# A change to a kernel

A Trainium2 kernel in raw Bass. Each change is traced through the code before it is run; then its result is given, and at the end why.

## The inputs

From the reference program:

~~~python
D_MODEL = 1024
BATCH = 1
SEQ = 512
DEPTH = 2
GRID_W = 64
CTX_LEN = 256
HEAD_DIM = 64
N_HEADS_A = 8
N_KV_A = 2
N_HEADS_B = 8
N_KV_B = 2
BRANCH_WIDTH = 512
CONV_K = 3
WINDOW = 128
Q_BLOCK = 128
N_BRANCH = 3
N_EXPERTS = 16
EXPERT_HIDDEN = 1024
CAPACITY_FACTOR = 2
ROPE_BASE = 10000.0
EPS = 1e-6
NEG_INF = -1e30
KV_A = N_KV_A * HEAD_DIM
KV_B = N_KV_B * HEAD_DIM
KV_END = 2 * KV_A + 2 * KV_B
OFF_QA = KV_END
OFF_QB = OFF_QA + N_HEADS_A * HEAD_DIM
OFF_CONV = OFF_QB + N_HEADS_B * HEAD_DIM
OFF_GATE = OFF_CONV + 3 * BRANCH_WIDTH
PROJ_WIDTH = OFF_GATE + N_BRANCH * D_MODEL
DEPTH_2 = 1
A_HEADS = D_MODEL // (2 * HEAD_DIM)
A_KV_HEADS = max(1, A_HEADS // 4)
A_WINDOW = 128
B_HEADS = D_MODEL // (2 * HEAD_DIM)
B_PATTERNS = ((128, 1), (512, 4), (2048, 16))
BLOCK = 128
ROPE_THETA = 10000.0
NEG = -1e30
A_WIDTH = A_HEADS * HEAD_DIM
A_KV_WIDTH = A_KV_HEADS * HEAD_DIM
B_WIDTH = B_HEADS * HEAD_DIM
MIX_WIDTH = A_WIDTH + B_WIDTH
IN_WIDTH = sum(IN_SPLITS)
def setup_inputs(seed=0):
    out = dict(first_inputs(seed))
    for name, value in second_inputs(seed + 1).items():
        if name != "x":
            out[name + "_2"] = value
    return out
def setup_inputs(seed=0):
    import zlib
    import numpy as np
    out = dict(_drawn_inputs(seed))
    spreads = {}
    factors = {'ctx': 3.119,
     'g_mix': 4.549,
     'g_ffn': 5.887,
     'qg_a': 8.0,
     'kg_a': 8.0,
     'qg_b': 8.0,
     'kg_b': 8.0,
     'sink_b': 8.0,
     'norm_gain_2': 2.706,
     'q_norm_a_2': 8.0,
     'k_norm_a_2': 8.0,
     'sinks_a_2': 8.0,
     'q_norm_b_2': 8.0,
     'k_norm_b_2': 8.0}
    for name, (base, spread) in spreads.items():
        noise = np.random.default_rng([zlib.crc32(name.encode()), seed]).standard_normal(out[name].shape)
        drawn = base * np.exp(spread * noise) if base else spread * noise
        out[name] = __import__('jax').numpy.asarray(drawn.astype(out[name].dtype))
    for name, factor in factors.items():
        out[name] = (out[name] * factor).astype(out[name].dtype)
    return out
~~~

## The kernel

This version passes the check below. Parts that the changes do not touch are left out, as marked.

~~~python
from contextlib import ExitStack
import numpy as np
import concourse.bass as bass
from concourse import mybir
F32 = mybir.dt.float32
ALU = mybir.AluOpType
ACT = mybir.ActivationFunctionType
AX = mybir.AxisListType
P = 128
D = 1024
KD = D // P
NX, NC = 512, 256
NT = NX + NC
DEPTH = 2
HD = 64
# ... lines 16 to 20 left out
CX, CC = 2 * NX // E, 2 * NC // E
# ... lines 22 to 24 left out
RING = 6
# ... lines 26 to 36 left out
def constants():
# ... lines 38 to 42 left out
    for f in range(P):
        h = f // HD * HD
        c[h:h + HD, C_HEAD + f] = 1.0
    q, k = np.arange(P)[:, None], np.arange(P)[None, :]
    for n, b in enumerate((2, 2, 1, 0)):
# ... lines 48 to 56 left out
    n4 = HD // 4
# ... lines 58 to 60 left out
    n2 = HD // 2
    inv2 = np.float32(10000.0) ** (-np.arange(n2, dtype=np.float32) / np.float32(n2))
    ang2 = t.astype(np.float32)[:, None] * inv2
    for f in range(P):
        c[f, C_COS:C_COS + NX] = np.cos(ang[:, f % n2])
        c[f, C_SIN:C_SIN + NX] = np.sin(ang[:, f % n2]) * (-1 if f % HD < n2 else 1)
        c[f, C_COS2:C_COS2 + NX] = np.cos(ang2[:, f % n2])
        c[f, C_SIN2:C_SIN2 + NX] = np.sin(ang2[:, f % n2]) * (-1 if f % HD < n2 else 1)
    return c
class Count:
    def __init__(self, sem, keys):
        self.sem, self.at = sem, {k: n + 1 for n, k in enumerate(keys)}
        assert len(self.at) == len(keys)
def program(nc, x, c, ctx_in, c_ctx, w_ada, b_ada, g_mix, g_ffn, w_in, qg_a, kg_a, qg_b, kg_b, sink_b, conv_w,
            w_branch, w_out, w_router, w_e_gate, w_e_up, w_e_down, norm_gain_2, w_in_2, q_norm_a_2, k_norm_a_2,
            sinks_a_2, q_norm_b_2, k_norm_b_2, w_out_2, consts, out):
    with ExitStack() as stack:
        def sb(name, shape):
            return stack.enter_context(nc.sbuf_tensor(name, shape, F32))
        def sem(name):
            return stack.enter_context(nc.semaphore(name))
        ps = stack.enter_context(nc.psum_tensor("ps", [P, 8 * 512], F32))
        ring = sb("ring", [P, RING, 8 * CH])
        xT = sb("xT", [P, KD, NT])
        hT = sb("hT", [P, KD * NT])
        merged = sb("merged", [P, KD * NT])
        qbuf = sb("qbuf", [P, 4 * NT])
        obuf = sb("obuf", [P, 8 * NT])
        kbuf = sb("kbuf", [P, 2 * NT])
# ... lines 90 to 121 left out
        half_rows = nc.dram_tensor("expert_sums_c", (2 * NC, D // 2), F32).ap()
        sums = {"x": nc.dram_tensor("expert_sums_x", (NX, D), F32).ap(), "c": half_rows.rearrange("(t h) f -> t (h f)", h=2)}
        clear = qbuf[:, 0:D]
# ... lines 125 to 134 left out
        turn_terms = [by_tile[:, 4:8, 0:NX]] * 2 + [obuf[:, 4 * NX:8 * NX].rearrange("p (r t) -> p r t", t=NX)]
        rsn = pr[:, 3, 0:NX]
        conv_u = vbuf[:, 2 * D - NX:2 * D + NC]
        turned_band = hT[:].rearrange("p (k t) -> p k t", k=KD)[:, :, NX:NT].rearrange(
# ... lines 139 to 141 left out
        macc = [[vbuf[:, 0:D], vbuf[:, D:2 * D]],
                [kbuf[:, 0:D], pr[:].rearrange("p k t -> p (k t)")[:, 0:D]]]
        ADA_GROUPS = [(m, g) for m in range(DEPTH) for g in range(6) if (m, g) >= (0, 2)]
        rden_t = rs[:, 0:4 * P].rearrange("p (k t) -> p k t", k=4)
        turned = [b[:].rearrange("p (b k a g t) -> p b k a g t", b=2, k=6, a=2, g=2) for b in (merged, hT)]
        h3 = hT[:].rearrange("p (k t) -> p k t", k=KD)
        m3 = merged[:].rearrange("p (k t) -> p k t", k=KD)
        tok = merged[:].rearrange("p (t d) -> p t d", t=6)
        q3 = qbuf[:].rearrange("p (k t) -> p k t", k=4)
        o4 = obuf[:].rearrange("p (b k t) -> p b k t", b=2, k=4)
        k3 = kbuf[:].rearrange("p (k t) -> p k t", k=2)
# ... lines 153 to 156 left out
        q2a = qbuf[:, 0:4 * NX].rearrange("p (k t) -> p k t", k=4)
# ... lines 158 to 161 left out
        k2a = kbuf[:, 0:NX].rearrange("p (k t) -> p k t", k=1)
        v2 = vbuf[:].rearrange("p (t f) -> p t f", t=4)
        xtok = [xT[:, 0:4, NX:NT], xT[:, 4:8, NX:NT], qbuf[:, 4 * NX:4 * NX + D].rearrange("p (c f) -> p c f", f=CH),
                kbuf[:, NX:NX + D].rearrange("p (c f) -> p c f", f=CH)]
        xs3 = hT[:, 0:KD * 3 * P].rearrange("p (k s) -> p k s", k=KD)
        hidT = hT[:, KD * 3 * P:2 * KD * 3 * P].rearrange("p (k s) -> p k s", k=KD)
# ... lines 168 to 173 left out
        token_sums = [tuple(four(qbuf[:, n * D:(n + 1) * D]) for n in range(0)),
                      (h3[:, 0:4, NX:NT], h3[:, 4:8, NX:NT], m3[:, 0:4, NX:NT], four(vbuf[:, 0:D]))]
        weight_sums = [four(b) for b in (kbuf[:, D:D + 512], vbuf[:, 2 * D:2 * D + 512], pr[:].rearrange("p k t -> p (k t)")[:, D:D + 512],
# ... lines 177 to 179 left out
        gaps = [kbuf[:, D:D + 512], vbuf[:, 2 * D:2 * D + 512], sqrs[:, D:D + 512], qbuf[:, D:D + 512]]
        early_places = [obuf[:, 4 * D:6 * D], obuf[:, 2 * D:4 * D], vbuf[:, 0:2 * D]]
        late_places = [gaps, merged[:, 4 * D:6 * D], merged[:, 2 * D:4 * D], flat[:, 0:2 * D], [flat[:, 2 * D:3 * D], sqrs[:, 0:D]]]
        once_places = [[xT[:, 0:4, NX:NT], xT[:, 4:8, NX:NT]], hT[:, 2 * D:4 * D], [kbuf[:, 0:D], qbuf[:, D + 512:2 * D + 512]],
                       hT[:, 4 * D:6 * D], obuf[:, 0:2 * D]]
        places = early_places + late_places + once_places
        EARLY, LATE = len(early_places), len(late_places)
        GAPS, MIDDLE, SCRATCH, IN_XT, IN_KQ = (RING + EARLY + n for n in (0, 2, 4, 5, 7))
        ONCE_AT = (15, 19, 23, 27, 38)
        FIRST_PLACES = (MIDDLE - 1, MIDDLE, RING)
# ... lines 190 to 197 stand in the diff
        ye = obuf[:, 0:3 * D].rearrange("p (g d) -> p g d", g=3)
        gTx = kbuf[:, 0:2 * NX].rearrange("p (g t) -> p g t", g=2)
        gTc = kbuf[:, 2 * NX:2 * NX + NC]
        gates3 = route[:, :].rearrange("p (t e) -> p t e", t=6)
        copies = {"x": prob[:, 0, 0:NX].rearrange("p (t g e) -> p t g e", g=CX // 8, e=E),
                  "c": prob[:, 0, NX:NX + 2 * CC // 8 * E].rearrange("p (t g e) -> p t g e", g=CC // 8, e=E)}
# ... lines 204 to 218 left out
        w_full = [sem(f"weights_landed{i}") for i in range(RING + MORE)]
# ... lines 220 to 228 left out
        def units_first(l, br):
            units = []
            streams = [("x", i) for i in range(NX // P)] + ([("c", i) for i in range(NC // P)] if l == 0 else [])
            for st, i in streams:
                q0, mask = (i * P if st == "x" else NX + i * P), None
                if st == "c":
                    segs, lo, hi, tiles = [(0, NC, NX)], 0, NC, [4, 5]
                elif br == 0:
                    segs, lo, hi, tiles = [(0, NX, 0), (NX, NC, NX)], 0, NT, list(range(6))
                elif i == 0:
                    segs, lo, hi, tiles, mask = [(512, 2 * P, 0), (768, NC, NX)], 512, 1024, [0, 1, 4, 5], 3 * P
                else:
                    n = min(3, NX // P + 1 - i)
                    segs, lo, hi, mask = [(256, NC, NX), (512, n * P, (i - 1) * P)], 256, 512 + n * P, 0
                    tiles = [4, 5] + [i - 1 + m for m in range(n)]
                for g in range(4):
                    units.append(dict(br=br, q0=q0, t=q0 // P, g=g, heads=(g, 4 + g), kj=br,
                                      segs=segs, lo=lo, hi=hi, tiles=tiles, mask=mask, vcols=(0, HD)))
            return units
        def units_second(br):
            units = []
            for i in range(NX // P):
                a = max(0, i - 1) if br == 0 else 0
                n = (i - a + 1) * P
                for g in range(4):
                    heads = (g, 4 + g) if br == 0 else (2 * g, 2 * g + 1)
                    units.append(dict(br=br, q0=i * P, t=i, g=g, heads=heads, kj=0 if br == 0 else g, segs=[(0, n, a * P)],
                                      lo=0, hi=n, tiles=list(range(a, i + 1)),
                                      mask=M_BAND + 2 * P - n if br == 0 else M_DIL + 4 * P - n,
                                      vcols=(0, HD) if br == 0 else (P + heads[0] * HD, P + heads[1] * HD)))
# ... lines 259 to 264 left out
        def side_steps(l):
            steps, late = [], []
# ... lines 267 to 271 left out
            for m in range(4):
                for w in ("conv_c", "conv_x"):
                    for a in range(2 - l):
                        steps += [late + [("side", l, w, m, a, 0)]] + [[("side", l, w, m, a, q)] for q in range(1, (4, 2)[a])]
                        steps[-1].append((w, l, m, a))
                        late = [("conv_taps", l, m, a)] if w == "conv_x" else []
            return steps + [late]
        def last_rot(l, br):
            return ("rot", l, "qb3" if br else "qa3")
        def attention_order(l):
            units = UNITS[l]
            n, behind = len(units), TURN_BEHIND[l]
            order, side = [], side_steps(l)
            for s in range(n + 2 + behind):
                p = s - behind
                banks = (len(units[p]["tiles"]) + 1) // 2 if 0 <= p < n else 0
                if s < n:
                    order.append(("S", l, s))
                if p % 4 == 3 and 3 <= p < n:
                    order.append(("Q", l, p // 4))
                if banks:
                    order.append(("T", l, p, 0))
                if side:
                    order += side.pop(0)
                if s < n:
                    order.append(("E", l, s))
                    if s % 4 == 3 and (l, units[s]["br"]) in SINK:
                        order.append(("K", l, s // 4))
                if banks > 1:
                    order.append(("T", l, p, 1))
                if p % 4 == 0 and p >= 4:
                    order.append(("R", l, p // 4 - 1))
                if p >= 2:
                    h, part = (p - 2) // 2, p % 2
                    if h < n // 2:
                        order.append(("V", l, h, part))
                        if part and h % 2:
                            order.append(("O", l, h // 2))
                if banks > 2:
                    order.append(("T", l, p, 2))
            assert not side
            return order
        def pipelined(l, jobs):
            tiles = [j[1:] for j in jobs if j[0] == "qk"]
            order, waiting, made = [], [], 0
            for j in jobs:
                order.append(j)
                for stages in waiting:
                    order += stages.pop(0)
                waiting = [stages for stages in waiting if stages]
                if j[0] != "qk":
                    continue
                made += 1
                if made % 4 == 0 or made == len(tiles):
                    n = (made - 1) // 4
                    quad = tiles[4 * n:made]
                    sums = [("hs", l, n), ("inv", l, n), ("spread", l, n)]
                    normed = [("nrm",) + t for t in quad] + [("swap", l, n)]
# ... lines 330 to 341 stand in the diff
                return jobs
            def long(j):
                return {"hsum": 0, "wsum": 0, "gate2": 2}.get(j[0], 1)
            assert not any(j[0] in SHORT for j in jobs)
            groups = [(m, g) for m in range(DEPTH) for g in range(6) if (m, g) >= (0, 2)]
            todo = [("acc",) + group + (q,) for group in groups for q in range(4)]
            count, passed, share = len(todo), 0, sum(map(long, jobs)) - 4
            order, due = [], []
            for j in jobs:
                order.append(j)
                passed += long(j)
                while due and due[0][0] <= passed:
                    order.append(due.pop(0)[1])
                while todo and (count - len(todo)) * share < passed * count:
                    k = todo.pop(0)
                    order.append(k)
                    if k[3] == 3:
                        due += [(passed + 2, ("rsum",) + k[1:3]), (passed + 3, ("adag",) + k[1:3])]
            assert not todo
            return order + [k for _, k in due]
        def tail_first():
# ... lines 363 to 372 left out
            jobs = [("rb", 0), x_job(0), ("rr", 0), c_job(0), x_job(1), x_logits(0), c_job(1), x_job(2), x_logits(1), c_logits(0)]
            for d in range(3, KD):
                jobs += [x_job(d), x_logits(d - 1)]
            jobs += [c_logits(1), x_logits(KD - 1), ("ss", 0, "x"), ("lt", 0, "x"), ("tok", 0, 0), ("tok", 0, 1), ("affT", 0, "x")]
            jobs += picks("x", 0, 2) + [c_job(2)] + picks("x", 2, 3) + [c_job(3), c_logits(2), ("tok", 0, 2)]
            jobs += picks("x", 3, 5) + [c_job(4), c_logits(3), ("tok", 0, 3)] + picks("x", 5, 7) + [c_job(5)] + picks("x", 7, 8)
            jobs += [("rep", 0, "x"), c_logits(4), c_job(6), ("chosen", 0, "x"), c_logits(5), c_job(7), c_logits(6), c_logits(7)]
            jobs += [("ss", 0, "c"), ("lt", 0, "c"), ("tok", 0, 4), ("tok", 0, 5), ("affT", 0, "c")]
            return jobs + picks("c", 0, CC // 8) + [("rep", 0, "c")]
        def tail_second():
            jobs = [("rb", 1), ("wout", 1, 0, "x"), ("rr", 1)]
            for d in range(1, KD):
                jobs += [("wout", 1, d, "x"), ("lg", 1, d - 1, "x")]
            jobs += [("lg", 1, KD - 1, "x"), ("ss", 1, "x"), ("lt", 1, "x"), ("tok", 1, 0), ("tok", 1, 1), ("affT", 1, "x")]
            jobs += [("tok", 1, 2), ("tok", 1, 3)] + [("pick", 1, "x", it) for it in range(CX // 8)]
            return jobs + [("rep", 1, "x"), ("chosen", 1, "x")]
        def plan_layer(l):
            first = [("qk", l, "ka"), ("qk", l, "kb")] + [("qk", l, f"{w}{j}") for w in ("qa", "qb") for j in range(4)]
            if l == 1:
                first = first[2:4] + first[0:2] + first[4:]
            first += [("v", l, 0), ("v", l, 1)]
# ... lines 394 to 398 left out
                dense[3:3] = [("wsum",) + pairs[0]]
                dense[2:2] = [("hsum", l)]
            for at, p in enumerate(pairs):
                dense += [("gate2",) + p] + [("wsum",) + q for q in pairs[at + 1:at + 2]]
                dense += [("branch", l, p[1], 2 * p[2] + m) for m in range(2)]
            first, late = pipelined(l, first)
# ... lines 405 to 413 stand in the diff
        def plan_second():
            first = list(RAW) + [("v", 2, 0)] + [("qk", 2, f"qa{j}") for j in range(2, 4)]
            first += [("qk", 2, f"kb{j}") for j in range(4)] + [("qk", 2, f"qb{j}") for j in range(4)]
            first += [("v", 2, 1), ("v", 2, 2)] + [("silg", 2, d) for d in range(4)]
            return pipelined(2, first)[0] + attention_order(2) + [("wt", 2, m, t) for m in range(4) for t in range(NX // P)]
        SEVEN = ("p1", "p6", "p5", "p7", "p2", "p4", "p3")
        PLAN = {0: plan_layer(0), 1: plan_layer(1), 2: plan_second()}
        PH = [(0, "mix"), (1, "mix"), (2, "mix")]
        STREAMS = [(0, "x"), (0, "c"), (1, "x")]
# ... lines 423 to 425 left out
        def of(*kinds):
            return [j for j in every if j[0] in kinds]
# ... lines 428 to 435 left out
        acc_ready = event("squares_added", STREAMS)
# ... lines 437 to 445 left out
        hs_of = {n: [j for j in PLAN[n] if j[0] == "hs"] for n in range(3)}
        rms_ready = event("root_ready", [("norm", 0, "mix")] + hs_of[0] + [("ss", 0, "x"), ("ss", 0, "c"), ("norm", 1, "mix", 0), ("norm", 1, "mix", NX)]
                          + hs_of[1] + [("ss", 1, "x"), ("norm", 2, "mix")] + hs_of[2])
        hs_number = {j: n for m in range(3) for n, j in enumerate(hs_of[m])}
        qsq_ready = event("head_square_ready", of("qk"))
        inverted = event("head_roots_inverted", of("hs"))
        qn_ready = event("head_normed", of("nrm"))
        q_ready = event("head_rotated", of("rot"))
        s_spread = sem("head_roots_spread")
        s_swapped = sem("head_halves_swapped")
        quads, quad_of, place_of = {}, {}, {}
        for n in range(3):
            tiles = [j[1:] for j in PLAN[n] if j[0] == "qk"]
            for at, t in enumerate(tiles):
                quad_of[t], place_of[t] = ("hs", n, at // 4), at % 4
                quads.setdefault(("hs", n, at // 4), []).append(t)
        def kinds(quad):
# ... lines 463 to 469 stand in the diff
            return out
        swap_at, spread_at, before_quad = {}, {}, {}
# ... lines 472 to 480 stand in the diff
        oc_ready = event("conv_ready", of("conv_b"))
        s_ready = event("scores_copied", [j + (a,) for j in of("S") for a in range(2)])
        p_ready = event("exp_ready", [j + (a,) for j in of("E") for a in range(2)])
        sd_ready = event("sink_shifted", of("K"))
        sx_ready = event("sink_exp_ready", of("K"))
# ... lines 486 to 494 left out
        for l in range(DEPTH):
            dense_jobs = [j for j in PLAN[l] if j[0] in ("gate2", "branch")]
            last = [None, None]
            for j in dense_jobs:
                if j[0] == "gate2":
                    before_pair[j[1:]] = tuple(last)
                last["gate2 branch".split().index(j[0])] = j
# ... lines 502 to 522 left out
        s_clear, s_zeroed = sem("zero_rows_set"), sem("expert_sums_zeroed")
# ... lines 524 to 527 left out
        job = {}
# ... lines 529 to 532 left out
        def first_pieces(i):
# ... lines 534 to 544 left out
            else:
                for n, u in enumerate((12, 13, 14, 17)):
                    put(u, ("back", i, 2 * n), ("back", i, 2 * n + 1))
                for n, u in enumerate((18, 19)):
# ... lines 549 to 566 left out
        for i in range(ROUNDS):
            for u in range(AHEAD if i == 0 else 0, 4 * len(HALF_ORDER)):
                pieces = first_pieces(i).get(u, [])
# ... lines 570 to 575 left out
                for n, part in enumerate((1, "c") if by_pair else (0, 1, "c")):
# ... lines 577 to 581 left out
        def first_of(*kinds):
            return [p for p in FIRST_PIECES if p[0] in kinds]
# ... lines 584 to 595 left out
        def first_bank(p):
            return SIDE_BANK[FIRST_PIECES.index(p) % 2]
        def side_pieces(i):
# ... lines 599 to 605 left out
            else:
                for d, r in enumerate((20, 22, 24, 26, 28, 30, 34, 38)):
# ... lines 608 to 614 left out
        for i in range(ROUNDS):
            pieces_at = side_pieces(i)
            if i == 0:
                pieces_at.update({d - 1: [("in", 0, d)] for d in range(1, KD)})
            for r in range(len(WEIGHT_ORDER) * KD):
                PAIR_STEPS += [("piece", p) for p in pieces_at.get(r, [])]
# ... lines 621 to 640 left out
        LOOPC = {}
# ... lines 642 to 647 left out
        second_first = {}
# ... lines 649 to 685 left out
        def paired(w, lo, jj):
            hs = [2 * jj, 4 + 2 * jj, 2 * jj + 1, 5 + 2 * jj]
            return [((slice(None), 8, slice(None), slice(n * HD, (n + 1) * HD)), cols(w, lo + h * HD, HD))
                    for n, h in enumerate(hs)]
        def by_heads(w, lo, n, k):
            return [((slice(a * HD, (a + 1) * HD), k, slice(0, 4), slice(0, n)),
                     w[a * 4 * HD:(a + 1) * 4 * HD, lo:lo + n].rearrange("(g d) f -> d g f", d=HD)) for a in range(2)]
# ... lines 693 to 697 left out
        assert len(LAST_FIRST) == RLEN
        def first_chunk(i, *key):
            return LOOPC[0] + i * RLEN + (LAST_FIRST if i + 1 == ROUNDS else ROUND).index(key)
        SPLIT = (IN_XT, IN_KQ, SCRATCH)
        def expert_dst(l, s, e):
            place = ring[:, s, :] if s < RING else places[s - RING]
            if l == 0:
                return place[:, e * 1024:(e + 1) * 1024].rearrange("p (k f) -> p k f", k=2)
            return place[e] if s in SPLIT or s == GAPS else place
        def by_expert(s):
            return expert_dst(1, s, 0).rearrange("p (e f) -> p e f", e=2)
        def second_weights(s, j, h):
            if s == GAPS:
# ... lines 711 to 715 left out
        def expert_loads(l, i, r, s):
# ... lines 717 to 726 left out
            if s == GAPS:
# ... lines 728 to 732 left out
        def chunk_of(j):
            kind, l, t = j[0], j[1], j[2]
            if kind == "qk":
                n = int(t[2:] or 0)
                if t[0] == "k" and l < 2:
                    return ("kv", l, "ab".index(t[1])), 0
# ... lines 739 to 790 left out
        for n, jobs in enumerate((FIRST + PLAN[0], PLAN[1], PLAN[2])):
            for j in jobs:
# ... lines 793 to 795 left out
            if n < DEPTH:
                LOOPC[n] = len(chunks)
                for i in range(ROUNDS):
                    for r in range(RLEN):
                        s = second_place(i * RLEN + r) if n else first_place(i)
                        if n and s >= RING:
                            second_first.setdefault(s, len(chunks))
                        add_chunk(("expert", n, i, r), expert_loads(n, QUAD * i, r, s), s)
        def load_params(eng, l):
# ... lines 805 to 816 left out
            for n, g in enumerate((qg_a, kg_a, qg_b, kg_b)):
                for r in range(2):
                    param(prob[PQK + n:PQK + n + 1, l, r * HD:(r + 1) * HD], g[l:l + 1, :])
            param(sinks[:, l, :], sink_b[l].partition_broadcast(P))
            if l == 1:
                rows(PEXTRA, norm_gain_2[0])
                for n, g in enumerate((q_norm_a_2, k_norm_a_2, q_norm_b_2, k_norm_b_2)):
                    for r in range(2):
                        param(prob[PEXTRA + 8 + n:PEXTRA + 9 + n, 1, r * HD:(r + 1) * HD], g)
# ... lines 826 to 829 left out
        def summed(quad):
            wide = [r for r, t in enumerate(quads[quad]) if width(*t) == NT]
            return [(slice(0, 32 * len(quads[quad])), 0, NX)] + ([(slice(32 * wide[0], 32 * (wide[-1] + 1)), NX, NT)] if wide else [])
        def halves(w):
            return [(0, 512)] + ([(512, w)] if w > 512 else [])
        def qk_dest(l, name):
            if l < 2:
                return {"ka": k3[:, 0, :], "kb": k3[:, 1, :]}.get(name) if name[0] == "k" else o4[:, "ab".index(name[1]), int(name[2]), :]
# ... lines 838 to 845 stand in the diff
                group = k3 if name[0] == "k" else obuf[:].rearrange("p (k t) -> p k t", k=8)
                m += "ab".index(name[1]) * (1 if name[0] == "k" else 4)
            else:
                group = {"ka": k2a, "qa": q2a, "kb": k2b, "qb": q2b}[name[:2]]
            return group[:, m:m + n, 0:NX]
        def gain_col(l, name):
            n = ("qa", "ka", "qb", "kb").index(name[:2])
            return pv[:, l, PQK + n:PQK + n + 1] if l < 2 else pv[:, 1, PEXTRA + 8 + n:PEXTRA + 9 + n]
        def attn_bufs(l, br):
            if l < 2:
                return o4[:, br], k3, lambda t, c0: v4[:, br, t, c0:c0 + HD]
            return (q2a, q2b)[br], (k2a, k2b)[br], lambda t, c0: v2[:, t, c0:c0 + HD]
# ... lines 858 to 870 left out
        def turned_to(j):
            l, p, b = j[1:]
            n = min(2, len(UNITS[l][p]["tiles"]) - 2 * b)
            to = exps_of(l, p)[:, p // 2 % 2, 2 * b:2 * b + n, :, p % 2, :]
            at = TBANK[bank_of[j]]
            return to, ps[:, at:at + n * 256].rearrange("p (k a t) -> p k a t", k=n, a=2)
# ... lines 877 to 880 left out
        o_number = {j[1:]: n for n, j in enumerate(of("O"))}
# ... lines 882 to 885 left out
        def _(pe):
# ... lines 887 to 901 left out
            def begin(key, slot=None):
# ... lines 903 to 910 left out
                job[key] = [slot, n, None]
# ... lines 912 to 914 left out
            def part(mm, key):
                slot = job[key][0]
                parts[slot] += 1
                mm.then_inc(full[slot], 1)
                job[key][2] = parts[slot]
# ... lines 920 to 949 left out
            def seven_products(j):
# ... lines 951 to 961 left out
                def times(name, bank, lhs, rhs, first):
                    for k in range(4):
                        mm = pe.matmul(ps[:, bank:bank + HALF], lhs[:, k, :], rhs[:, k, :],
                                       start=first and k == 0, stop=k == 3, skip_group_check=not first)
# ... lines 966 to 991 left out
            def run(j):
                kind, l = j[0], j[1]
                if kind == "side":
# ... lines 995 to 1005 left out
                    if k == KD - 1:
                        part(mm, key)
                        chunk_end[cn] = (full[SIDE], job[key][2])
# ... lines 1009 to 1018 left out
                elif kind == "wt":
# ... lines 1020 to 1028 left out
                    chunk_end[cn] = (full[job[j][0]], job[j][2])
                elif kind in ("conv_c", "conv_x", "hsum", "wsum") or kind == "silg" and j in job:
                    pass
                elif kind == "gate2":
                    seven_products(j)
                elif kind in ("qk", "conv_b", "gate", "silg", "branch", "wout"):
# ... lines 1035 to 1038 left out
                    if kind == "branch":
# ... lines 1040 to 1044 left out
                        product(j, None, w, q3 if br == 2 else o4[:, br], wd, 4)
# ... lines 1046 to 1055 left out
                    chunk_end[cn] = (full[job[j][0]], job[j][2])
                elif kind == "v":
                    ck, m = chunk_of(j)
                    cn, slot = weights(ck)
                    n, nt = (P, 6) if l < 2 else (P, 4) if j[2] == 0 else (CH, 4)
                    if j == ("v", 2, 0):
# ... lines 1062 to 1067 stand in the diff
                    part(mm, j)
                    chunk_end[cn] = (full[job[j][0]], job[j][2])
                elif kind == "adf":
                    g, q = j[2:]
                    if q == 0:
                        pe.wait_ge(sil_ready, 1)
# ... lines 1074 to 1103 left out
                elif kind == "rsum":
                    need(acc_used, ("acc",) + j[1:] + (3,))
                    b = begin(j)
                    for w in range(2):
                        for r in range(4):
                            mm = pe.matmul(ps[32 * r:32 * (r + 1), b + w * CH:b + (w + 1) * CH], ones[:, 0:32],
                                           macc[ADA_GROUPS.index(j[1:]) % 2][w][:, r * CH:(r + 1) * CH], start=True, stop=True, tile_position=(0, 32 * r))
# ... lines 1111 to 1133 left out
                elif kind == "lg":
# ... lines 1135 to 1141 left out
                    mm = pe.matmul(ps[0:E, BANK[slot]:BANK[slot] + e - a], wrs[:, "xc".index(st), d, :], xT[:, d, a:e],
# ... lines 1143 to 1145 left out
                elif kind == "ss":
                    t0, t1 = TILES_OF[j[2]]
                    need(acc_ready, j[1:])
# ... lines 1149 to 1173 left out
                    for t in range(t0, t1):
                        o = b + (t - t0) * P
                        mm = pe.transpose(ps[0:GROUPS[j[2]] * E, o:o + P], copies[j[2]][:, t - t0].rearrange("p g e -> p (g e)"), ident)
                    part(mm, j)
                elif kind == "chosen":
                    need(picked, j[1:])
# ... lines 1180 to 1185 stand in the diff
                    need(qsq_ready, ("qk",) + quads[j][-1])
                    b = begin(j, HEAD_SUMS)
                    for a, e in halves(NT):
                        for r, t in enumerate(quads[j]):
                            if width(*t) >= e:
                                mm = pe.matmul(ps[32 * r:32 * (r + 1), b + a:b + e], con[:, C_HEAD + HD - 16:C_HEAD + HD + 16],
                                               squares[r][:, a:e], start=True, stop=True, tile_position=(0, 32 * r))
                    part(mm, j)
                elif kind in ("inv", "spread", "nrm", "swap", "rot"):
                    pass
                elif kind == "S":
                    u = UNITS[l][j[2]]
                    q, k, _ = attn_bufs(l, u["br"])
                    if first_of_branch(l, j[2]):
                        need(q_ready, last_rot(l, u["br"]))
                    b = [begin(j + (a,), a) for a in range(2)]
                    for n, (c0, w, k0) in enumerate(u["segs"]):
                        for a in range(2):
                            r = slice(a * HD, (a + 1) * HD)
# ... lines 1205 to 1208 left out
                elif kind == "T":
# ... lines 1210 to 1213 left out
                    for n, m in enumerate(range(2 * j[3], min(2 * j[3] + 2, len(u["tiles"])))):
# ... lines 1215 to 1224 left out
                elif kind == "V":
                    h, late = j[2:]
                    u = UNITS[l][2 * h]
                    v = attn_bufs(l, u["br"])[2]
                    if first_of_branch(l, 2 * h) and not late:
# ... lines 1230 to 1232 left out
                    if not late:
# ... lines 1234 to 1241 left out
                    tiles, own = u["tiles"], (l, u["br"]) == (2, 1)
                    steps = [(g, m, a) for g in (range(2) if own else (None,)) for m in range(len(tiles)) for a in range(2)]
                    cut = len(steps) // 4 * 2 or 1
                    for g, m, a in steps[cut:] if late else steps[:cut]:
                        r = slice(a * HD, (a + 1) * HD)
# ... lines 1247 to 1250 left out
                        mm = pe.matmul(out_, v(tiles[m], col), exp_, start=m == 0, stop=m == len(tiles) - 1,
                                       tile_position=(0, a * HD))
                    mm.then_inc(pv_done.sem, 1)
            def experts_first():
                for slot in (HEAD_SUMS, SIDE):
                    pe.wait_ge(free[slot], used[slot])
                def piece(p):
                    kind, i, n = p
                    at = FIRST_PIECES.index(p)
# ... lines 1260 to 1320 left out
                for step in FIRST_STEPS:
# ... lines 1322 to 1333 left out
                    b = SET[HALF_ORDER.index((w, half)) % 2]
# ... lines 1335 to 1396 left out
            def experts_second():
                keep_clock(pair_bank("eg", 0, 0), 4)
                def piece(p):
# ... lines 1400 to 1407 left out
                    at = PIECES.index(p)
# ... lines 1409 to 1436 left out
                def first_raw(d):
# ... lines 1438 to 1442 left out
                    b = BANK[job[RAW[0]][0]]
                    mm = pe.matmul(ps[:, b:b + NX], ring3(slot)[:, d, 0:P], m3[:, d, 0:NX], start=d == 0, stop=d == KD - 1)
                    if d == KD - 1:
                        part(mm, RAW[0])
                        chunk_end[cn] = (full[job[RAW[0]][0]], job[RAW[0]][2])
                    b = BANK[job["norm", 2, "mix"][0]]
# ... lines 1449 to 1452 left out
                for step in PAIR_STEPS:
# ... lines 1454 to 1464 left out
                    n = LOOPC[1] + i * RLEN + ROUND.index((w, pair, k))
# ... lines 1466 to 1471 left out
                    for j in range(2):
                        for h in range(2):
                            for e in range(2):
                                s0 = pair * P + e * CX
                                to = ps[e * CX:(e + 1) * CX, b + h * 512:b + (h + 1) * 512]
                                if own[e] == IN_XT:
                                    to = to.rearrange("p (h f) -> p h f", h=2)
                                mm = pe.matmul(to, lhs[:, k - 1 + j, s0:s0 + CX], second_weights(own[e], j, h),
# ... lines 1480 to 1495 left out
            run(("pv", 0))
            for j in FIRST:
                run(j)
            for l in range(DEPTH):
                for j in PLAN[l]:
                    run(j)
# ... lines 1502 to 1504 left out
            for j in PLAN[2][1:]:
                run(j)
        @block.sync
        def _(sp):
            def load(n):
                slot = chunk_at[n][0]
                if chunk_prev[n] is not None:
                    done, value = chunk_end[chunk_prev[n]]
                    sp.wait_ge(done, value)
                if RING <= n - LOOPC[0] < RING + len(FIRST_PLACES):
                    done, value = chunk_end[LOOPC[0] - 1]
                    sp.wait_ge(done, value)
                    if slot == RING:
                        sp.wait_ge(rows_written[0, "x"], 64)
                        sp.wait_ge(rows_written[0, "c"], 32)
                elif second_first.get(slot) != n:
# ... lines 1521 to 1528 stand in the diff
                    sp.wait_ge(rows_written[1, "x"], 64)
# ... lines 1530 to 1536 stand in the diff
                        dst = by_expert(slot)
                    elif len(at) == 2:
                        dst = expert_dst(at[0], slot, at[1])
                    else:
                        rows, k, ks, cs = at
                        dst = ring3(slot, k)[rows, ks, cs]
                    sp.dma_start(dst, src).then_inc(w_full[slot], 16)
            def write_rows(l, st, a, e):
                for t in range(a, e):
                    r = (t - TILES_OF[st][0]) * P
                    sp.wait_ge(tok_ready.sem, tok_ready.at["tok", l, t])
                    sp.dma_start(rows[l, st][r:r + P, :], token_rows[l][:, t, :]).then_inc(rows_written[l, st], 16)
            sp.dma_start(con[:, 0:C_HEAD], consts[:, 0:C_HEAD]).then_inc(s_ident, 16)
            sp.dma_start(tok[:, 0:4, :], x[0].rearrange("(t p) d -> p t d", p=P)).then_inc(s_x, 16)
            sp.dma_start(tok[:, 4:6, :], ctx_in[0].rearrange("(t p) d -> p t d", p=P)).then_inc(s_x, 16)
            for n in range(RING + 4):
                load(n)
            sp.dma_start(con[:, C_HEAD:C_HELD], consts[:, C_HEAD:C_HELD]).then_inc(s_const, 16)
            end = RING + 4
            for n in range(end, LOOPC[0] + 3):
                load(n)
            write_rows(0, "x", 0, 2)
            load(LOOPC[0] + 3)
            write_rows(0, "x", 2, 4)
            load(LOOPC[0] + 4)
            load(LOOPC[0] + 5)
            write_rows(0, "c", 4, 6)
# ... lines 1564 to 1578 stand in the diff
                sp.wait_ge(out_added.sem, out_added.at[j])
                sp.dma_start(out[0, t * P:(t + 1) * P, m * CH:(m + 1) * CH], xtok[t][:, m, :]).then_inc(s_out, 16)
            sp.wait_ge(s_out, 16 * len(of("wt")))
        @block.gpsimd
        def _(pool):
            phases = [0]
# ... lines 1585 to 1593 left out
            def add_rows(i):
                if i == 0:
                    pool.wait_ge(s_zeroed, 16 * NT // P)
                for pair in range(2):
                    pool.wait_ge(first_out.sem, first_out.at[i, pair])
                    for e in range(2):
                        n = QUAD * i + 2 * pair + e
                        own = slice(e * CX, (e + 1) * CX)
                        pool.indirect_dma_start(sums["x"], bass.IndirectOffsetOnAxis(slots[0:CX, 0, n:n + 1], 0),
# ... lines 1603 to 1608 left out
            def bring_back():
                for t in range(NT // P):
                    st, r = ("x", t * P) if t < NX // P else ("c", t * P - NX)
                    pool.dma_start(back[t], sums[st][r:r + P, :]).then_inc(s_back, 16)
            def spread_and_swap(quad):
                l = quad[1]
                pool.wait_ge(inverted.sem, inverted.at[quad])
                col = NT if hs_number[quad] % 2 == 0 else 0
                for r, t in enumerate(quads[quad]):
                    w = width(*t)
                    root_rows = bass.AP(sqrs, 32 * r * 2 * NT + col, [[2 * NT, 32], [0, P // 32], [1, w]])
                    pool.dma_start(inverse_of(quad)[:, r, 0:w], root_rows).then_inc(s_spread, 16)
                pool.wait_ge(qn_ready.sem, qn_ready.at[("nrm",) + quads[quad][-1]])
                if before_quad[quad]:
# ... lines 1623 to 1631 stand in the diff
            pool.wait_ge(s_clear, 1)
            spread_and_swap(hs_of[0][0])
            pool.wait_ge(q_ready.sem, q_ready.at["rot", 0, "ka"])
            for t in range(NT // P):
                st, r = ("x", t * P) if t < NX // P else ("c", t * P - NX)
                pool.dma_start(sums[st][r:r + P, :], clear).then_inc(s_zeroed, 16)
            for quad in hs_of[0][1:]:
                spread_and_swap(quad)
            for l in range(DEPTH):
                if l == 1:
                    for quad in hs_of[1]:
                        spread_and_swap(quad)
# ... lines 1644 to 1649 left out
                    for n, vector in enumerate(in_order):
# ... lines 1651 to 1675 left out
            for quad in hs_of[2]:
                spread_and_swap(quad)
        class Engine:
# ... lines 1679 to 1690 left out
            def read(self, key):
                slot, _, value = job[key]
                self.eng.wait_ge(full[slot], value)
                return BANK[slot]
            def release(self, key):
                self.eng.sem_inc(free[job[key][0]], 1)
# ... lines 1697 to 1701 left out
        def _(act):
# ... lines 1703 to 1719 left out
            def root(to, key, w, n):
                b = A.read(key)
                A.do(func(to[:, 0:w], ps[:, b:b + w], ACT.Sqrt, bias=epsn[:, n == D:(n == D) + 1]), rms_ready, key)
# ... lines 1723 to 1748 left out
            def run(j):
# ... lines 1750 to 1768 left out
                elif kind == "qk":
                    w = width(l, j[2])
                    n = hs_number[quad_of[j[1:]]]
# ... lines 1772 to 1778 left out
                    A.do(func(squares[place_of[j[1:]]][:, 0:w], qk_dest(*j[1:])[:, 0:w] if j in RAW else ps[:, b:b + w], ACT.Square), qsq_ready, j)
                elif kind == "hs":
# ... lines 1781 to 1818 left out
                elif kind == "ss":
# ... lines 1820 to 1825 left out
                    sums = ps[:, b:b + 2 * (t1 - t0)].rearrange("p (t z) -> p t z", z=2)[:, :, 0]
# ... lines 1827 to 2033 left out
            for j in PLAN[2]:
                run(j)
        @block.vector
        def _(dve):
# ... lines 2038 to 2041 left out
            V.do(v.memset(epsn[:, 0:1], HD * EPS))
# ... lines 2043 to 2045 left out
            def params(l):
# ... lines 2047 to 2049 left out
                V.do(v.tensor_scalar(pv[:, l, PQK:PQK + 4], pv[:, l, PQK:PQK + 4], HD ** 0.5, None, ALU.mult))
# ... lines 2051 to 2071 left out
            def accumulate(j):
# ... lines 2073 to 2075 left out
                n = ADA_GROUPS.index((l, g))
# ... lines 2077 to 2090 left out
            def modulation_group(j):
# ... lines 2092 to 2102 left out
                for m, (sc_, gain_at) in enumerate(((SC1, PG_MIX), (SC2, PG_FFN))):
# ... lines 2104 to 2126 left out
            def run(j):
# ... lines 2128 to 2148 left out
                elif kind == "pv":
# ... lines 2150 to 2152 left out
                    V.do(v.tensor_scalar(pv[:, 1, PEXTRA + 8:PEXTRA + 12], pv[:, 1, PEXTRA + 8:PEXTRA + 12], HD ** 0.5, None, ALU.mult))
# ... lines 2154 to 2166 left out
                elif kind == "inv":
                    quad = ("hs",) + j[1:]
                    V.need(rms_ready, quad)
                    root, parts = roots[hs_number[quad] % 2], summed(quad)
                    for r, a, e in parts:
                        ins = v.reciprocal(root[r, a:e], root[r, a:e])
                        if a == parts[-1][1]:
                            V.do(ins, inverted, quad)
                        else:
                            V.do(ins)
                elif kind == "nrm":
                    dve.wait_ge(s_spread, spread_at[quad_of[j[1:]]])
                    t = qk_dest(*j[1:])[:, 0:w]
                    V.do(v.scalar_tensor_tensor(t, t, gain_col(*j[1:]), inverse_of(quad_of[j[1:]])[:, place_of[j[1:]], 0:w], ALU.mult, ALU.mult),
# ... lines 2181 to 2190 stand in the diff
                elif kind == "conv_x":
                    m, half = j[2:]
                    a, e = ((0, 512), (512, NT))[half]
                    u, y = conv_u, q3[:, m]
                    tap = [pv[:, l, PCONV + 4 * t + m:PCONV + 4 * t + m + 1] for t in range(3)]
                    if (l, m, half) == (0, 0, 0):
                        dve.wait_ge(s_zeroed, 16 * NT // P)
# ... lines 2198 to 2202 left out
                elif kind == "conv_taps":
                    m, half = j[2:]
                    a, e = ((0, 512), (512, NT))[half]
                    u, y = conv_u, q3[:, m]
# ... lines 2207 to 2209 left out
                elif kind == "conv_b":
                    y = q3[:, j[2]]
# ... lines 2212 to 2234 left out
                elif kind == "gate2":
                    b, c = BANK[job[j][0]] + 512, BANK[job[j + ("c",)][0]]
# ... lines 2237 to 2286 left out
                elif kind == "rr":
                    b = V.read(j)
                    for n, (t0, t1) in enumerate(((0, 4), (4, 6))):
# ... lines 2290 to 2292 left out
                elif kind == "lg" and j[2]:
# ... lines 2294 to 2298 left out
                    if d == KD - 1:
                        V.do(ins, acc_ready, (l, st))
# ... lines 2301 to 2336 left out
                elif kind == "S":
# ... lines 2338 to 2340 left out
                    if j[2] >= keep:
                        before = of_pair[j[1], j[2] - keep][-1]
# ... lines 2343 to 2383 left out
                elif kind == "O":
# ... lines 2385 to 2387 left out
                    sums = ps[:, b:b + 512].rearrange("p (k t) -> p k t", k=4)
# ... lines 2389 to 2599 left out
~~~

## The check

Each version is built for the chip and then run in the instruction-level simulator with its race detector on. The run must end, and the outputs must be finite and agree with the reference within bounds. A version can fail by a data race, a semaphore race, a deadlock, NaN or inf, wrong values, a read of memory that it has not written, or a refusal by the build. The simulator fills memory that was never written with NaN and refuses most reads of bytes that still belong to an earlier tile.

## Change 1, to the kernel above

~~~diff
--- before.py
+++ after.py
@@ -190,8 +190,7 @@
         def square_of(l, d):
             if l == 0:
                 return h3[:, d, :]
-            at = 0 if d == 0 else 1 + (d - 1) % 4
-            return qbuf[:, at * NX:(at + 1) * NX] if at < 2 else kbuf[:, (at - 2) * NX:(at - 1) * NX]
+            return qbuf[:, 0:NX] if d == 0 else hT[:, (d - 1) % 4 * NX:((d - 1) % 4 + 1) * NX]
         xs_pair = [hT[:, n * 2 * KD * P:(n + 1) * 2 * KD * P].rearrange("p (k s) -> p k s", k=KD) for n in range(2)]
         hid_pair = hT[:, 4 * KD * P:6 * KD * P].rearrange("p (k s) -> p k s", k=KD)
         hid = qbuf[:].rearrange("p (h g f) -> p h g f", h=2, g=3)
@@ -330,12 +329,13 @@
                     rots = [("rot",) + t for t in quad]
                     if made == len(tiles) and l < 2:
                         (rots_before,), = waiting
-                        waiting = [[rots_before[:2] + sums[:1]]]
-                        late = [rots_before[2:] + sums[1:], normed, rots]
+                        order += sums
+                        waiting = [[rots_before[:2]]]
+                        late = {1: rots_before[2:3], 2: rots_before[3:], 3: normed[:1], 4: normed[1:], 7: rots[:1], 8: rots[1:]}
                     else:
                         waiting.append([sums, normed, rots])
             assert not waiting
-            return order, late if l < 2 else []
+            return order, late if l < 2 else {}
         SHORT = ("rb", "rr", "lg")
         def with_modulation(l, jobs):
             if l > 0:
@@ -405,9 +405,9 @@
             if l == 1:
                 first.insert(1, ("nc", l))
             attention = attention_order(l)
-            assert late[2][-1] == last_rot(l, 1) and last_rot(l, 0) in first
-            for n, jobs in enumerate(late):
-                at = attention.index(("S", l, 2 * n + 1)) + 1
+            assert last_rot(l, 0) in first
+            for n, jobs in late.items():
+                at = attention.index(("S", l, n)) + 1
                 attention[at:at] = jobs
             return first + attention + with_modulation(l, dense) + (tail_first, tail_second)[l]()
         RAW = (("qk", 2, "ka"), ("qk", 2, "qa0"), ("qk", 2, "qa1"))
@@ -463,7 +463,7 @@
             out = []
             for r, t in enumerate(quads[quad]):
                 before = quads[quad][r - 1][1] if out else ""
-                if out and t[1][-1].isdigit() and (before[:2] == t[1][:2] or t[0] < 2 and before[0] == t[1][0] == "q"):
+                if out and t[1][-1].isdigit() and before[:2] == t[1][:2]:
                     out[-1][1] = r + 1
                 else:
                     out.append([r, r + 1])
@@ -472,9 +472,11 @@
         swaps, spreads, quad_before = 0, 0, None
         for j in of("hs"):
             before_quad[j], quad_before = quad_before, j
-            swaps += len(kinds(j)) * P // (HD // 2) * 16
+            for a, e in kinds(j):
+                swaps += P // (HD // 2) * 16
+                swap_at.update({t: swaps for t in quads[j][a:e]})
             spreads += len(quads[j]) * 16
-            swap_at[j], spread_at[j] = swaps, spreads
+            spread_at[j] = spreads
         v_ready = event("values_ready", of("v"))
         cg_ready = event("conv_gate_copied", of("conv_c"))
         cu_used = event("conv_input_used", of("conv_taps"))
@@ -838,8 +840,10 @@
             return {"ka": k2a, "qa": q2a, "kb": k2b, "qb": q2b}[name[:2]][:, int(name[2:] or 0), :]
         def inverse_of(quad):
             return q3[:, 2:4, :] if quad[1] < 2 and quad[2] == 2 else inverse_roots[quad[1]]
-        def exchange_of(quad):
-            return q3[:, 2:4, 0:NX] if quad[1] < 2 and quad[2] == 2 else turn_terms[quad[1]]
+        def exchange_of(quad, a, e):
+            if quad[1] == 2 or quad[2] == 0 or quad[2] == 1 and e <= 2:
+                return turn_terms[quad[1]][:, a:e, :]
+            return q3[:, a - 2:e - 2, 0:NX] if quad[2] == 1 else q3[:, 2 + a:2 + e, 0:NX]
         def tiles_from(l, name, n):
             m = int(name[2:] or 0)
             if l < 2:
@@ -1062,6 +1066,8 @@
                         need(h_ready, (2, "mix", KD - 1, 0))
                     b = begin(j)
                     for t in range(nt):
+                        if l < 2 and j[2] == 0 and t == 1:
+                            run(("hs", l, 2))
                         for k in range(KD):
                             mm = pe.matmul(ps[:, b + t * n:b + (t + 1) * n], h3[:, k, t * P:(t + 1) * P],
                                            ring3(slot)[:, k, m * P:m * P + n], start=k == 0, stop=k == KD - 1)
@@ -1180,6 +1186,8 @@
                     b = begin(j)
                     mm = spread_ranks(b, j[2])
                     part(mm, j)
+                elif kind == "hs" and l < 2 and j[2] == 2 and ("v", l, 0) not in job:
+                    pass
                 elif kind == "hs":
                     if j == hs_of[0][0]:
                         pe.wait_ge(s_const, 16)
@@ -1521,8 +1529,6 @@
                     pass
                 elif slot == IN_XT:
                     sp.wait_ge(hpre.sem, hpre.at[1, "mix", KD - 1, NX])
-                elif slot == IN_KQ or slot == GAPS:
-                    sp.wait_ge(acc_ready.sem, acc_ready.at[1, "x"])
                 elif slot == MIDDLE - 1:
                     sp.wait_ge(xw_ready.sem, xw_ready.at["wout", 1, KD - 1, "x"])
                 elif slot == MIDDLE:
@@ -1530,7 +1536,7 @@
                 elif MIDDLE < slot <= SCRATCH:
                     sp.wait_ge(chosen_ready.sem, chosen_ready.at[1, "x"])
                     sp.wait_ge(rows_landed[1, "x"], 32)
-                elif slot >= RING:
+                elif slot >= RING or slot == GAPS:
                     sp.wait_ge(gate_used.sem, gate_used.at["branch", 1, 1, KD - 1])
                 for at, src in chunks[n]:
                     if at[0] is None:
@@ -1564,15 +1570,13 @@
             end = LOOPC[0] + RING
             for n in range(end, LOOPC[1] + EARLY):
                 load(n)
-            later = ONCE_AT.index(23)
-            for r in ONCE_AT[:later] + ONCE_AT[later + 1:]:
+            ahead = ONCE_AT + tuple(second_first[GAPS + n] - LOOPC[1] for n in range(1))
+            for r in sorted(ahead):
                 load(LOOPC[1] + r)
             for n in range(LOOPC[1] + EARLY, len(chunks)):
-                if second_first.get(MIDDLE - 1) == n:
-                    load(LOOPC[1] + ONCE_AT[later])
                 if second_first.get(MIDDLE) == n:
                     write_rows(1, "x", 0, 4)
-                if n - LOOPC[1] not in ONCE_AT:
+                if n - LOOPC[1] not in ahead:
                     load(n)
             for j in of("wt"):
                 m, t = j[2:]
@@ -1623,9 +1627,11 @@
                     pool.wait_ge(q_ready.sem, q_ready.at[("rot",) + quads[before_quad[quad]][-1]])
                 for a, e in kinds(quad):
                     tiles = tiles_from(*quads[quad][a], e - a)
+                    if quad[1:] == (0, 1) and a == 2:
+                        pool.wait_ge(s_zeroed, 16 * NT // P)
                     for r in range(0, P, HD // 2):
                         to, at = slice(r, r + HD // 2), r + HD // 2 if r % HD == 0 else r - HD // 2
-                        pool.dma_start(exchange_of(quad)[to, a:e, :], tiles[at:at + HD // 2]).then_inc(s_swapped, 16)
+                        pool.dma_start(exchange_of(quad, a, e)[to], tiles[at:at + HD // 2]).then_inc(s_swapped, 16)
             load_params(pool, 1)
             pool.memset(clear, 0.0).then_inc(s_clear, 1)
             pool.dma_start(wr[:, :, :], w_router[0].rearrange("(k p) e -> p k e", p=P)).then_inc(s_router, 16)
@@ -2181,10 +2187,10 @@
                          qn_ready, j)
                 elif kind == "rot":
                     t = qk_dest(*j[1:])[:, 0:NX]
-                    turn_term = exchange_of(quad_of[j[1:]])[:, place_of[j[1:]], :]
+                    turn_term = exchange_of(quad_of[j[1:]], place_of[j[1:]], place_of[j[1:]] + 1)[:, 0, :]
                     if j[1:] == (0, "ka"):
                         dve.wait_ge(s_const, 16)
-                    dve.wait_ge(s_swapped, swap_at[quad_of[j[1:]]])
+                    dve.wait_ge(s_swapped, swap_at[j[1:]])
                     V.do(v.tensor_tensor(turn_term, turn_term, con[:, C_SIN:C_SIN + NX], ALU.mult))
                     V.do(v.tensor_tensor(t, t, con[:, C_COS:C_COS + NX], ALU.mult))
                     V.do(v.tensor_tensor(t, t, turn_term, ALU.add), q_ready, j)
~~~

### Trace

**Step 1. Hunks in order.**
- `square_of`: for l=1 the rotating squares go to hT[0:2048]; d=0 stays in qbuf[0:512]. kbuf is no longer used.
- `pipelined`: `sums` of the last quad go in before v0. `late` becomes a dict keyed by S index.
- `plan_layer`: late pieces go in after S1, 2, 3, 4, 7 and 8.
- `kinds`: qa and qb no longer merge.
- `swap_at`: keyed by tile, with a running count per group.
- `exchange_of(quad, a, e)`: tiles 2 and 3 of quad 1 use q3[0:2].
- PE: hs of quad 2 runs inside v0 before t=1.
- SP: the `acc_ready` wait for IN_KQ and GAPS is dropped. IN_KQ at r=23 and the GAPS chunk move ahead.
- Pool: a wait on `s_zeroed` is added for quad (0,1), and swaps use the new destinations.
- DVE rot: waits on `swap_at[j[1:]]`.

**Step 2. Squares and freed places.** hT[0:2048] lies below the places `hT[:, 2 * D:4 * D]` and `hT[:, 4 * D:6 * D]`. The accumulator at qbuf[0:512] misses IN_KQ (qbuf 1536:2560, kbuf 0:1024) and GAPS (qbuf 1024:1536, kbuf 1024:1536). Could a square overwrite hT while gate matmuls read it? A square of d≥1 follows wout d of the same layer, whose matmul follows the gate matmuls. The Trainium skill's TensorE page states that MATMULs complete in program order, so those reads are over.

**Step 3. Removed `acc_ready` wait.** Both slots now fall to `elif slot >= RING or slot == GAPS:` and wait on `gate_used.at["branch", 1, 1, KD - 1]`. With kbuf no longer holding squares, the remaining readers there are attention and gate2 weight sums, both ahead of that branch. IN_KQ also covers part of q3 tiles 2 and 3, read by branch 2. The `pairs` order is left out, so this point stays open. SP's extra stop comes after every load below LOOPC[1]+EARLY, so dense weights are not held back.

**Step 4. Planning by hand, l=0.** Tiles are ka kb qa0 qa1 | qa2 qa3 qb0 qb1 | qb2 qb3. After made=8, `waiting` holds three stages: qb2 pops sums and qb3 pops normed. At made=10 `(rots_before,), = waiting` matches one list of one stage. hs, inv and spread of quad 2 follow; v0 then pops rot qa2 and qa3, and `waiting` is empty. rot qa3 is in `first`, so the assert holds. qb0 rotates after S1, qb1 after S2, qb2 after S7 and qb3 after S8. Each branch has 4 units per row tile, so branch 0 in layer 1 has 16 units. If branch 1 follows it, as `last_rot` suggests, its first S is past S8.

**Step 5. hs inside v0.** On the first visit `("v", l, 0) not in job` is true and PE passes. `b = begin(j)` then records v0, and at t=1 `run(("hs", l, 2))` takes the real arm. It uses `HEAD_SUMS`, and no v group is open between t=0 and t=1. ACT waits for hs before v0's evacuation, but PE needs only v0's slot, whose earlier occupant is a qk tile handled before hs. No cycle shows.

**Step 6. New exchange bytes.** Quad 1, a=2, e=4 writes q3[:, 0:2, 0:NX], which is qbuf 0:512 and 768:1280. `clear` is qbuf 0:1024 and is still a DMA source; `pool.wait_ge(s_zeroed, 16 * NT // P)` closes that at 96. conv_x m=0 first lands at side step 9 for l=0 and step 7 for l=1, after rot qb1 at S2 on the same engine. Where conv_c copies its gate is left out; the DVE's own `s_zeroed` wait at conv_x suggests q3 is first written there. Quad 2 uses q3[2:4], written only after both nrm have read the inverses there. Shapes are [32, e-a, 512] on both sides.

**Step 7. What does the per-tile swap count promise?** Quad (0,0) gives kinds [0,1], [1,2], [2,4]: ka, kb, then qa0 with qa1. Each group issues four DMAs (r = 0, 32, 64, 96), each with `.then_inc(s_swapped, 16)`, so 64 per group. swap_at is ka 64, kb 128, qa0 and qa1 192. Before the change all four tiles waited for 192, the full set issued.

Now `dve.wait_ge(s_swapped, swap_at[j[1:]])` for ka waits for 64. Pool waits only once, on `qn_ready` of the quad's last tile, and then issues all twelve DMAs. For this quad nothing sits between the groups. When DVE waits for 64, the kb and qa groups can be in flight on the same semaphore.

**Step 8. Does queue order save it?** All twelve leave one Pool queue. The Trainium skill's DMA page says data on one engine and queue may finish out of order, that nothing orders the 16 engines, and that two in-flight DMAs sharing a semaphore can fill each other's count. Three ka DMAs plus a kb one, or partial increments from all, reach 64. Nothing closes this: 64 out of a possible 192 does not identify ka's four transfers.

**Step 9. Other instances.** Quad (0,1) is split at a=2, with tiles 0 and 1 waiting on base+64 and tiles 2 and 3 on base+128. The inserted `s_zeroed` wait says nothing about the qa swaps in flight. In layer 1 the groups are qa0/qa1, ka, kb, with the same exposure. Layer 2 has it wherever a quad mixes kinds. Only the last group of each quad is sound, because the next quad's swaps wait on `q_ready` of the previous quad's last rot.

**Step 10. Damage if it passes early.** rot ka multiplies `turn_term` in place while a swap DMA may still write it, and adds into `t`, the swap's source. That is a data race following from the ambiguous wait. `s_spread` keeps the sound form: nrm waits for the whole quad's count, and the next quad's spreads come after `qn_ready`.

**Step 11. Weighing.** Placement, planning and the PE nesting look consistent as far as printed. The partial waits on `s_swapped` are present on every schedule, starting at rot (0, "ka"), and different DMAs' increments can meet them. The forecast is a semaphore race, with the data race as its consequence. The remaining doubt is whether the simulator treats one Pool queue's completions as ordered.

Verdict before the run: it fails with a semaphore race (chance of passing: 17 in 100).

### Result

The version failed with a semaphore race.

~~~text
SemaphoreRace: DVE (I-15088) waits for semaphore $164 head_halves_swapped >= 64, which can be met by Pool (I-11501) (incremented it to 16), Pool (I-11502) (incremented it to 32), Pool (I-11503) (incremented it to 48), Pool (I-11504) (incremented it to 64) and also by Pool (I-11508) (incremented it to 128), Pool (I-11509) (incremented it to 144), Pool (I-11510) (incremented it to 160), Pool (I-11511) (incremented it to 176): on hardware the wait may pass after either.
~~~

## Trying a fix

Step 7, with steps 8 and 9, already found it: DVE's wait for `head_halves_swapped >= 64` is ka's; Pool's increments to 128, 144, 160 and 176 are later groups' in-flight DMAs. Each group must follow the previous group's full count; a Pool wait covers every quad.

~~~diff
--- before.py
+++ after.py
@@ -1628,4 +1628,6 @@
                 for a, e in kinds(quad):
                     tiles = tiles_from(*quads[quad][a], e - a)
+                    if a:
+                        pool.wait_ge(s_swapped, swap_at[quads[quad][a - 1]])
                     if quad[1:] == (0, 1) and a == 2:
                         pool.wait_ge(s_zeroed, 16 * NT // P)
~~~

Pool issues a later group only after the preceding group's increments have all landed, so none can stand in for them; the per-tile waits stay. The new wait depends only on DMAs already issued, so it adds no cycle and no semaphore. The remaining risk is a second fault hidden so far: the exchange in `q3[:, 0:2]` against left-out convolution lines, or the dropped `acc_ready` wait if branch 2 follows branch 1. Passing is more likely than not. Chance of passing: 77 in 100.

The patched version passed the check.

The run confirms that the patch cures the race, though the patched version was not run on a chip. The patch gives up the overlap between groups of one quad, which a semaphore per group in place of `s_swapped` would keep. The pass does not prove each other hunk alone.

## Why change 1 failed

The Trainium skill's DMA page gives the rule: DMAs in flight on one semaphore can fill each other's count. Among DMAs' increments of one semaphore, an increment beyond a wait's count is safe only when ordered after that wait or after the increments it counted. Before the change, the full quad's count and Pool's `q_ready` wait gave that order. On a chip the rotation could read `turn_term` before ka's halves land (not run).

The trace in hindsight. Steps 7 and 8 decided it, and their conclusions hold: the partial count does not identify its DMAs, and queue order is no defence. The result settles step 11's doubt for this wait: the simulator does not take the increments that one Pool queue's in-flight DMAs make on one semaphore as ordered. Step 10's data race on `turn_term` is likely but was not reported. Step 3 left the `pairs` order open, and step 5's earlier occupant of v0's slot rested on left-out lines. The patched version keeps those parts and passes, so the simulator met no fault in them. Step 9's other partial waits are covered by the same Pool wait, since it stands inside the loop over `kinds(quad)` for all quads.

To carry over. When a wait for a whole batch of DMAs is split into waits for parts of it, check that no later part can be in flight on the same semaphore. If one can, give each part its own semaphore, or order the later part after the earlier part's increments or after the wait for them, for example by a wait of the issuer between parts.
